# A change to a kernel

A Trainium2 kernel in raw Bass. Each change is traced through the code before it is run; then its result is given, and at the end why.

## The inputs

From the reference program:

~~~python
D_MODEL = 1024
BATCH = 1
SEQ = 256
DEPTH = 2
N_MIXERS = 2
N_GLA_LAYERS = (DEPTH + 1) // 2
N_ATTN_LAYERS = DEPTH // 2
GRID_W = 64
GLA_HEADS = 4
GLA_KEY_DIM = D_MODEL // 2
GLA_VAL_DIM = D_MODEL
GLA_DK = GLA_KEY_DIM // GLA_HEADS
GLA_DV = GLA_VAL_DIM // GLA_HEADS
GLA_GATE_RANK = 16
GLA_GATE_NORMALIZER = 16.0
GLA_CHUNK = 64
GLA_IN_DIM = 2 * GLA_KEY_DIM + 2 * GLA_VAL_DIM + 2 * GLA_GATE_RANK
ATTN_HEAD_DIM = 128
ATTN_Q_HEADS = D_MODEL // ATTN_HEAD_DIM
ATTN_KV_HEADS = 2
ATTN_GROUP = ATTN_Q_HEADS // ATTN_KV_HEADS
ATTN_QKV_DIM = (ATTN_Q_HEADS + 2 * ATTN_KV_HEADS) * ATTN_HEAD_DIM
QUERY_BLOCK = 128
ROPE_THETA = 10000.0
ROPE_PAIRS_PER_AXIS = ATTN_HEAD_DIM // 4
D_FF = 2816
CONV_WIDTH = 3
NORM_EPS = 1e-6
DEPTH_2 = 1
D_CONV = 1024
CONV_WIDTH_2 = 31
RWKV_HEAD = 64
RWKV_HEADS = D_MODEL // RWKV_HEAD
D_RWKV = RWKV_HEADS * RWKV_HEAD
DECAY_LORA = 64
AAA_LORA = 64
TS_WIDTH = 3 * D_RWKV + DECAY_LORA + AAA_LORA
RMS_EPS = 1e-6
LN_EPS = 1e-5
def setup_inputs(seed=0):
    out = dict(first_inputs(seed))
    for name, value in second_inputs(seed + 1).items():
        if name != "x":
            out[name + "_2"] = value
    return out
def setup_inputs(seed=0):
    import zlib
    import numpy as np
    out = dict(_drawn_inputs(seed))
    spreads = {}
    factors = {'norm_mix': 4.296,
     'norm_ffn': 5.729,
     'gla_b_gate_f': 2.891,
     'gla_b_gate_b': 2.954,
     'gla_norm': 8.0,
     'attn_q_norm': 23.378,
     'attn_k_norm': 28.658,
     'ffn_b_conv': 5.969,
     'ada_b_2': 8.0,
     'norm_g_2': 3.24,
     'conv_b_2': 64.0,
     'conv_ln_g_2': 64.0,
     'conv_ln_b_2': 64.0,
     'rwkv_w2_2': 64.0,
     'rwkv_a0_2': 8.0,
     'rwkv_a2_2': 3.282,
     'rwkv_k_k_2': 64.0,
     'rwkv_k_a_2': 8.0,
     'rwkv_gn_g_2': 52.12,
     'rwkv_gn_b_2': 64.0}
    for name, (base, spread) in spreads.items():
        noise = np.random.default_rng([zlib.crc32(name.encode()), seed]).standard_normal(out[name].shape)
        drawn = base * np.exp(spread * noise) if base else spread * noise
        out[name] = __import__('jax').numpy.asarray(drawn.astype(out[name].dtype))
    for name, factor in factors.items():
        out[name] = (out[name] * factor).astype(out[name].dtype)
    return out
~~~

## The kernel

This version passes the check below. Parts that the changes do not touch are left out, as marked.

~~~python
from contextlib import ExitStack
import numpy as np
import concourse.bass as bass
from concourse import mybir
F32 = mybir.dt.float32
F32R = mybir.dt.float32r
I32 = mybir.dt.int32
ALU = mybir.AluOpType
ACT = mybir.ActivationFunctionType
AX_X = mybir.AxisListType.X
P = 128
D = 1024
T = 256
KT = D // P
FF = 2816
FI = FF // 256
CH = 64
NC = T // CH
GH_ = 4
QH, KVH = 8, 2
RING = 3
# ... lines 22 to 25 left out
DECAY = -float(np.exp(np.float32(-0.5)))
# ... lines 27 to 50 left out
LAST = [_item for _s in range(-3, 9) for _item in STEP_BLOCKS[_s]]
PLACE = {_item: N_L3 + _i for _i, _item in enumerate(LAST)}
NAME_AT = {_n: _item for _item, _n in PLACE.items()}
N_COUT, N_ROUT, N_OUT = (PLACE[_name, 0] for _name in ("cout", "rout", "out"))
N_END = N_L3 + len(LAST)
QKV_ORDER = (4, 5, 0, 1, 2, 3)
def bank_of(n):
    if N_GIN + 8 <= n < N_GOUT:
        return 1
    if N_AOUT <= n < N_F1:
        return 5 + (n - N_AOUT) % RING
    if N_ROUT <= n < N_ROUT + 2:
        return 4 + n - N_ROUT
    return n % RING if n < N_L3 else n % 2
# ... lines 65 to 82 left out
NCST = _at
def constants():
# ... lines 85 to 104 left out
    src = s % CH
# ... lines 106 to 119 left out
        self.eng, self.sem, self.n, self.turn = eng, sem, 0, None
# ... lines 121 to 137 left out
def program(nc, a, out):
    with ExitStack() as ctx:
# ... lines 140 to 142 left out
        def sem(name):
            if name not in sems:
                sems[name] = ctx.enter_context(nc.semaphore(name))
            return sems[name]
        X = sb("x", [P, KT, T])
        HF = sb("hf", [P, KT, T])
        xh_at = nc.sbuf_base + -nc.sbuf_base % 32
        XH, XL = sb("xh", [P, KT, T], F32R), sb("xl", [P, KT, T], F32R)
        XB = nc.alloc_sbuf_tensor_at("x_returned", [P, KT, T], F32, offset=xh_at)[:]
# ... lines 152 to 156 left out
        WH = sb("wh", [P, RING, KT, BW], F32R)
        WL = sb("wl", [P, RING, KT, BW], F32R)
# ... lines 159 to 171 left out
        C = sb("consts", [P, NCST])
        U = sb("u", [P, 2, 2, T + 2])
        RS = sb("rs", [P, T])
        small = sb("small", [P, 64])
        mod = sb("mod", [P, 32])
# ... lines 177 to 179 left out
        eps_rms, eps_ln, eps_gn, half_ln = (C[:, NCST - 4 + j:NCST - 3 + j] for j in range(4))
        PS = [ctx.enter_context(nc.psum_tensor(f"bank{i}", [P, 512], F32))[:] for i in range(4)]
# ... lines 182 to 186 left out
        def vec(name, j=0, n=1):
            return V[:, COL[name] + j:COL[name] + j + n]
        ident, ones, blk, rot = cst("ident"), cst("ones"), cst("blk"), cst("rot")
# ... lines 190 to 197 left out
        w_hi_ready, w_lo_ready, block_done = sem("w_hi_ready"), sem("w_lo_ready"), sem("block_done")
        evacuated = sem("evacuated")
        out_added = sem("out_added")
        consts_landed = sem("consts_landed")
        def split_hi(act, n, i=0):
            act.wait_ge(raw_landed[n % RING], 16 * (n // RING + 1) + 16 * i)
            if n >= RING:
                act.wait_ge(block_done, n - RING + 1 + RING * i)
            nc.scalar.activation(WH[:, n % RING, :, :], RAW[:, n % RING, :, :], ACT.Copy)\
                .then_inc(w_hi_ready, 1)
        def split_lo(eng, n, i=0):
            eng.wait_ge(w_hi_ready, n + 1 + RING * i)
            eng.tensor_tensor(WL[:, n % RING, :, :], RAW[:, n % RING, :, :],
                              WH[:, n % RING, :, :].bitcast(F32), ALU.subtract).then_inc(w_lo_ready, 1)
        def load(sp, n, src, i=0):
            if n >= RING:
                sp.wait_ge(w_lo_ready, n - RING + 1 + RING * i)
# ... lines 215 to 217 left out
            sp.dma_start(dst, src).then_inc(raw_landed[n % RING], 16)
        def split_hi_half(act, n, half):
            if half == 0:
                act.wait_ge(raw_landed[n % RING], 16 * (n // RING + 1))
                act.wait_ge(block_done, n - RING + 1)
# ... lines 223 to 226 left out
        def split_lo_half(dve, n, half):
# ... lines 228 to 232 left out
            if half:
                ins.then_inc(w_lo_ready, 1)
        def cols(w, c0):
            return w[:, c0:c0 + BW].rearrange("(k p) n -> p k n", p=P)
        def three(ps, wh, wl, xh, xl, start, stop, moving_weights=False):
            if moving_weights:
                nc.tensor.matmul(ps, xh, wh, start=start, stop=False)
                nc.tensor.matmul(ps, xh, wl, start=False, stop=False)
                return nc.tensor.matmul(ps, xl, wh, start=False, stop=stop)
            nc.tensor.matmul(ps, wh, xh, start=start, stop=False)
            nc.tensor.matmul(ps, wh, xl, start=False, stop=False)
            return nc.tensor.matmul(ps, wl, xh, start=False, stop=stop)
        def product(pe, n, bank, xh, xl, i=0, moving_weights=False, ready=None, between_halves=None):
            pe.wait_ge(w_lo_ready, n + 1 + RING * i)
            s = n % RING
            for m in range(2):
                ps = PS[bank][:, m * T:(m + 1) * T]
# ... lines 250 to 261 left out
            last.then_inc(block_done, 1)
# ... lines 263 to 276 left out
        def _(sp):
            sp.dma_start(X[:, :, :], a["x"]).then_inc(sem("x_landed"), 16)
            sp.dma_start(C[:, :], a["consts"]).then_inc(consts_landed, 16)
            sp.dma_start(V[:, :], a["vecs"]).then_inc(consts_landed, 16)
# ... lines 281 to 283 left out
            sp.dma_start(w_up[:, 0, :], a["gla_w_gate_up_f"]).then_inc(sem("rank_landed"), 16)
            sp.dma_start(w_up[:, 1, :], a["gla_w_gate_up_b"]).then_inc(sem("rank_landed"), 16)
# ... lines 286 to 290 left out
            def mlp(layer, n0):
                up, down = a["ffn_w_up"][layer], a["ffn_w_down"][layer]
                down_b = down.rearrange("(i k p) n -> i p k n", k=2, p=P)
                load(sp, n0, cols(up, 0))
                load(sp, n0 + 1, cols(up, FF))
                with sp.Fori(0, FI - 1) as i:
                    def upc(first):
                        return up[:, bass.ds(i * BW + (first + BW), BW)].rearrange("(k p) n -> p k n", p=P)
                    load(sp, n0 + 2, upc(0), i)
                    load(sp, n0 + 3, upc(FF), i)
                    load(sp, n0 + 4, down[bass.ds(i * BW, BW), :].rearrange("(k p) (c n) -> p k c n", p=P, n=BW), i)
                load(sp, n0 + 3 * FI - 1, down[(FI - 1) * BW:FF, :].rearrange("(k p) (c n) -> p k c n", p=P, n=BW))
            mlp(0, N_F0)
            for j, part in enumerate(QKV_ORDER):
                load(sp, N_QKV + j, cols(a["attn_w_qkv"], part * BW))
            columns(a["attn_w_out"], N_AOUT, 0, 4)
            mlp(1, N_F1)
            sp.wait_ge(sem("attn_split"), QH)
            sp.dma_start(w_lora, w_in[:, 6 * D:6 * D + P].rearrange("(k p) n -> p k n", p=P))\
                .then_inc(sem("lora_landed"), 16)
            sp.dma_start(w2a2[0:64, :], a["rwkv_w2_2"]).then_inc(sem("lora_landed"), 16)
            sp.dma_start(w2a2[64:128, :], a["rwkv_a2_2"]).then_inc(sem("lora_landed"), 16)
            sources = {"val": (w_in, 0), "gate": (w_in, D), "og": (w_in, 2 * D), "r": (w_in, 3 * D),
                       "k": (w_in, 4 * D), "v": (w_in, 5 * D), "rog": (w_in, 6 * D + P),
                       "gc": (w_in, 7 * D + P), "gr": (w_in, 8 * D + P), "cout": (a["w_conv_out_2"], 0),
                       "rout": (a["w_rwkv_out_2"], 0), "out": (a["w_out_2"], 0)}
            for n in range(N_L3, N_END):
                name, j = NAME_AT[n]
                w, c0 = sources[name]
                load(sp, n, cols(w, c0 + j * BW))
                if (name, j) == ("val", 0):
                    sp.wait_ge(sem("normed"), 20)
                    sp.dma_start(a["x_aside"], X[:, :, :]).then_inc(sem("x_aside_stored"), 16)
                if (name, j) == ("cout", 3):
# ... lines 325 to 333 stand in the diff
        LA = tiles(24, 8)
        QD, KI, KE = tiles(32, 8), tiles(40, 8), tiles(48, 8)
        TMP8 = tiles(56, 8)
        OT = tiles(56, 8)
        SF = [tiles(24, 3), tiles(0, 3)]
        SBK = [tiles(27, 3), flat(3, 3).rearrange("p (a t) -> p a t", a=3)]
        KET = [flat(30, 2), flat(6, 2)]
        ATT = sb("att", [P, 2, P])
        ATTS = [ATT, HF[:, 6, :].rearrange("p (a t) -> p a t", a=2)]
        GSQ = [HF[:, 2 * h:2 * h + 2, :] for h in range(3)] + [tiles(44, 2)]
# ... lines 344 to 355 left out
        QK_AT = (8, 0, 2, 4, 6)
# ... lines 357 to 376 left out
        ST, RHS = ATT[:, 0, 0:64], ATT[:, 1, 0:64]
        GNS = w_r[:, :, :].rearrange("p k n -> p (k n)")
        LORA = RS
        HEADS = (slice(0, 64), slice(64, 128))
        ACROSS = ((HEADS[0], HEADS[1]), (HEADS[1], HEADS[0]))
        YM = X
        GC = V_
        U31 = flat(55, 9)[:, 0:KT * (T + 30)].rearrange("p (k t) -> p k t", k=KT)
        S8 = tiles(55, 8)
# ... lines 386 to 391 stand in the diff
        ada_v = a["ada_w_2"].rearrange("(k p) n -> p k n", p=P)
        @block.gpsimd
        def _(pool):
            pool.wait_ge(sem("rms_split"), 4)
            pool.wait_ge(sem("gla_out_split"), 2)
            for k in range(KT):
                if k >= 2:
                    pool.wait_ge(sem("ada_summed"), k - 1)
                pool.dma_start(ada_ring[k % 2], ada_v[:, k, :]).then_inc(sem(f"ada_landed{k % 2}"), 16)
# ... lines 401 to 405 left out
        def put_blocks(s, names, last=24):
# ... lines 407 to 418 left out
        for q, item in enumerate((("hi", N_ROUT + 2, 0), ("hi", N_ROUT + 2, 1), ("lo", N_ROUT + 2, 0),
                                  ("lo", N_ROUT + 2, 1))):
# ... lines 421 to 433 left out
        def _(pe):
            def sums(i):
                for g in range(4):
                    pe.wait_ge(sem("squares_ready"), 4 * i + g + 1)
                    for k in (2 * g, 2 * g + 1):
                        last = nc.tensor.matmul(PS[3][:, 0:T], ones, HF[:, k, :], start=k == 0, stop=k == KT - 1)
                last.then_inc(sem("square_sums"), 1)
            def early_product(i, n, bank):
                eh, el = EARLY[i]
                pe.wait_ge(w_lo_ready, n + 1)
                s = n % RING
                for m in range(2):
                    for k in range(KT):
# ... lines 447 to 450 left out
                        if m == 0 and k % 2:
                            pe.wait_ge(sem("squares_ready"), 4 * i + k // 2 + 1)
                            for kk in (k - 1, k):
                                summed = nc.tensor.matmul(PS[3][:, 0:T], ones, HF[:, kk, :], start=kk == 0,
                                                          stop=kk == KT - 1)
                            if k == KT - 1:
                                summed.then_inc(sem("square_sums"), 1)
                last.then_inc(block_done, 1)
            def out_projection(n0, a0, xh, xl, ready=None):
                for j in range(4):
                    if j >= RING:
                        pe.wait_ge(out_added, a0 + j - RING + 1)
                    product(pe, n0 + j, bank_of(n0 + j), xh, xl, ready=None if j else ready)
            def mlp(layer, n0, e0):
# ... lines 465 to 473 left out
                def down(n, s, i=0, first=False, last=False):
                    pe.wait_ge(w_lo_ready, n + 1 + RING * i)
                    pe.wait_ge(sem("hidden_split"), g0 + s + 1 + i)
                    wh = WH[:, n % RING, :, :].rearrange("p (k c) n -> p k (c n)", k=2)
                    wl = WL[:, n % RING, :, :].rearrange("p (k c) n -> p k (c n)", k=2)
                    for k in range(2):
                        for m in range(KT):
                            ps = PS[4 + m // 2][:, (m % 2) * T:(m % 2 + 1) * T]
# ... lines 482 to 484 left out
                            nc.tensor.matmul(ps, wh[:, k, ms], GH[:, k, :], start=start, stop=False,
                                             skip_group_check=True)
                            nc.tensor.matmul(ps, wh[:, k, ms], GL[:, k, :], start=False, stop=False,
                                             skip_group_check=True)
                            ins = nc.tensor.matmul(ps, wl[:, k, ms], GH[:, k, :], start=False, stop=stop,
                                                   skip_group_check=True)
                            if stop and m in (1, 3, 5):
                                ins.then_inc(sem("down_summed"), 1)
                    ins.then_inc(block_done, 1)
                if layer == 0:
                    pe.wait_ge(out_added, 3)
# ... lines 496 to 510 left out
            def ada(k):
                pe.wait_ge(sem(f"ada_landed{k % 2}"), 16 * (k // 2 + 1))
                if k == 0:
                    pe.wait_ge(sem("silu_c_ready"), 1)
                    pe.wait_ge(sem("rstd_ready"), 2)
# ... lines 516 to 595 left out
            def gla_gate(j, m):
                n = N_GIN + 8 + j
                if m == 0:
                    pe.wait_ge(w_lo_ready, n + 1)
# ... lines 600 to 604 left out
                if m:
                    last.then_inc(block_done, 1)
# ... lines 607 to 647 left out
            for j in range(6):
# ... lines 649 to 653 left out
                elif j == 1:
                    pe.wait_ge(sem("rstd_ready"), 3)
# ... lines 656 to 688 left out
            def out_part(j, half):
                n = N_AOUT + j
                if half == 0:
                    pe.wait_ge(w_lo_ready, n + 1)
                    if j == RING:
                        pe.wait_ge(out_added, 5)
                for k in range(4 * half, 4 * half + 4):
                    for m in range(2):
                        ps = PS[bank_of(n)][:, m * T:(m + 1) * T]
                        wh, wl = (w[:, n % RING, k, m * P:(m + 1) * P] for w in (WH, WL))
                        if j == 0 or half == 0:
                            pe.wait_ge(sem("attn_split"), k + 1)
                        nc.tensor.matmul(ps, wh, GH[:, k, :], start=k == 0 and m == 0, stop=False,
                                         skip_group_check=True)
                        nc.tensor.matmul(ps, wh, GL[:, k, :], start=False, stop=False, skip_group_check=True)
                        last = nc.tensor.matmul(ps, wl, GH[:, k, :], start=False, stop=k == KT - 1,
                                                skip_group_check=True)
                if half:
                    last.then_inc(block_done, 1)
# ... lines 708 to 740 left out
            def lora():
                pe.wait_ge(sem("lora_landed"), 48)
                for k in range(KT):
                    last = nc.tensor.matmul(PS[3][:, 0:T], w_lora[:, k, :], HF[:, k, :], start=k == 0, stop=k == KT - 1)
                last.then_inc(sem("lora_rows"), 1)
            def bank_freed(n):
                if n < N_L3 + 2:
                    return
                if N_ROUT <= n < N_ROUT + 2:
                    pe.wait_ge(sem("inverse_ready"), 8)
                    return
                m = max(k for k in range(N_L3, n) if bank_of(k) == bank_of(n))
                if m < N_COUT:
                    pe.wait_ge(evacuated, taken(m))
                elif m < N_ROUT:
                    pe.wait_ge(sem("cout_used"), m - N_COUT + 1)
                elif m < N_OUT:
                    pe.wait_ge(sem("rout_used"), m - N_ROUT + 1)
                else:
                    pe.wait_ge(out_added, 8 + m - N_OUT + 1)
            def operands(n, m, k):
                s, ms = n % RING, slice(m * P, (m + 1) * P)
                hi, lo = {"cout": (CYH, CYL), "rout": (YH, XL), "out": (GH, GL)}.get(NAME_AT[n][0], (XH, XL))
                return (PS[bank_of(n)][:, m * T:(m + 1) * T], WH[:, s, k, ms], WL[:, s, k, ms], hi[:, k, :],
                        lo[:, k, :])
            def unit(n, u):
                if u == 0:
                    pe.wait_ge(w_lo_ready, n + 1)
                    bank_freed(n)
                m = u // 4
                for k in (2 * (u % 4), 2 * (u % 4) + 1):
                    if n == N_L3 and m == 0 and k % 2 == 0:
# ... lines 773 to 780 stand in the diff
            def rout_part(j, k):
                n = N_ROUT + j
                if k == 0:
                    pe.wait_ge(w_lo_ready, n + 1)
                    bank_freed(n)
                pe.wait_ge(sem("rwkv_split"), k + 1)
                for m in range(2):
                    ps, wh, wl, xh, xl = operands(n, m, k)
                    nc.tensor.matmul(ps, wh, xh, start=k == 0 and m == 0, stop=False, skip_group_check=True)
                    nc.tensor.matmul(ps, wh, xl, start=False, stop=False, skip_group_check=True)
                    last = nc.tensor.matmul(ps, wl, xh, start=False, stop=k == KT - 1, skip_group_check=True)
                if k == KT - 1:
                    last.then_inc(block_done, 1)
            def whole(n):
                for u in range(8):
                    unit(n, u)
            def ln(step):
                if step == 0:
                    pe.wait_ge(sem("conv_done"), 1)
                    pe.wait_ge(sem("gn_rstd"), 5)
                    for g in range(KT):
                        last = nc.tensor.matmul(PS[2][:, 0:T], ones, CONV[:, g, :], start=g == 0, stop=g == KT - 1)
                    last.then_inc(sem("ln_sums"), 1)
                if step == 3:
                    pe.wait_ge(sem("ln_squares"), 1)
                    for g in range(KT):
                        last = nc.tensor.matmul(PS[2][:, 0:T], ones, S8[:, g, :], start=g == 0, stop=g == KT - 1)
# ... lines 808 to 850 left out
            def middle(p, r):
                sc = SC[p % 2]
                if r == 0:
# ... lines 854 to 857 left out
                    for x, name in enumerate(("scores_b", "scores_k")):
                        for c in range(NC):
                            for rows in HEADS:
                                ps = PS[4 + x][rows, :].rearrange("p (y c t) -> p y c t", y=2, c=NC)
# ... lines 862 to 864 left out
                elif r == 1:
# ... lines 866 to 878 left out
                    for rows, other in ACROSS:
                        nc.tensor.matmul(PS[4][other, 0:T], ident[rows, rows], XT0[rows, :], start=True, stop=False,
                                         skip_group_check=True)
# ... lines 882 to 916 left out
            def chain(p, r):
# ... lines 918 to 920 left out
                if hop == 0:
# ... lines 922 to 937 left out
                    if c:
                        for rows in HEADS:
                            nc.tensor.matmul(PS[7][rows, oc], ST[rows, :], kr[rows, 1, c, :], start=False, stop=False,
                                             skip_group_check=True)
# ... lines 942 to 949 left out
                else:
# ... lines 951 to 955 left out
                    if c < NC - 1:
                        for x in range(2):
                            for rows in HEADS:
                                last = nc.tensor.matmul(PS[3][rows, 128:192], TK[p % 2][rows, c, x, :],
                                                        uv[x][rows, c, :], start=x == 0, stop=x == 1,
                                                        skip_group_check=True)
                        last.then_inc(sem("update_summed"), 1)
                    for x in range(2):
                        for rows in HEADS:
                            last = nc.tensor.matmul(PS[7][rows, oc], uv[x][rows, c, :], sc[x][rows, 1, c, :],
                                                    start=c == 0 and x == 0, stop=x == 1, skip_group_check=True)
# ... lines 967 to 969 left out
            whole(N_L3)
            lora()
            whole(N_L3 + 1)
            whole(N_L3 + 2)
            for s in range(-2, 9):
                for r in range(12):
                    if r == 2 and 0 <= s + 1 < 8:
                        turn_v(s + 1)
                    if 0 <= s < 8:
                        chain(s, r)
                    if 0 <= s + 1 < 8:
                        middle(s + 1, r)
                    slot(s, r)
                    if s + 2 < 8:
# ... lines 984 to 994 stand in the diff
            def ck(ap):
                return ap.rearrange("p (c t) -> p c t", c=NC)
            def logs_and_exps():
                nc.scalar.preload_act_table_set("natural_log_exp_and_others")
            def rsqrt(dst, sums, scale, eps, name):
                ch.step(nc.scalar.activation(dst, sums, ACT.Ln, scale=scale, bias=eps))
                nc.scalar.activation(dst, dst, ACT.Exp, scale=-0.5).then_inc(sem(name), 1)
            def squares(i, src=X):
                for g in range(4):
                    if i:
                        act.wait_ge(sem("x_ready"), 4 * (i - 1) + g + 1)
                    nc.scalar.activation(HF[:, 2 * g:2 * g + 2, :], src[:, 2 * g:2 * g + 2, :], ACT.Square)\
                        .then_inc(sem("squares_ready"), 1)
            def early(i, w):
                for g in range(4):
                    act.wait_ge(sem("x_ready"), 4 * (i - 1) + g + 1)
                    for k in (2 * g, 2 * g + 1):
                        ins = nc.scalar.activation(EARLY[i][0][:, k, :], X[:, k, :], ACT.Identity, scale=vec(*w(k)))
                    ins.then_inc(sem("early_hi"), 1)
                    nc.scalar.activation(HF[:, 2 * g:2 * g + 2, :], X[:, 2 * g:2 * g + 2, :], ACT.Square)\
                        .then_inc(sem("squares_ready"), 1)
            def norm_split(i, last=False, then=None):
                logs_and_exps()
                act.wait_ge(sem("square_sums"), i + 1)
                rsqrt(RS, PS[3][:, 0:T], 1.0 / D, eps_rms, "rstd_ready")
                if last:
                    return
                if then is not None:
                    split_hi(act, then)
                for g in range(4):
                    act.wait_ge(sem("normed"), 4 * i + g + 1)
                    nc.scalar.activation(XH[:, 2 * g:2 * g + 2, :], HF[:, 2 * g:2 * g + 2, :], ACT.Copy)\
                        .then_inc(sem("rms_hi"), 1)
            def take(n, j, e0, dst, func=ACT.Copy, scale=1.0):
                if n + 2 < N_END:
                    split_hi(act, n + 2)
                act.wait_ge(block_done, n + 1)
                src = PS[bank_of(n)][:, :].rearrange("p (m t) -> p m t", m=2)
                nc.scalar.activation(dst, src, func, scale=scale).then_inc(evacuated, 1)
# ... lines 1034 to 1040 left out
            def hidden_copy(g0, s, n, i=0):
                act.wait_ge(sem("hidden_ready"), g0 + s + 1 + i)
                nc.scalar.activation(GH[:, 0:2, :], HID, ACT.Copy).then_inc(sem("hidden_hi"), 1)
            def mlp(layer, n0):
                g0 = layer * FI
                def take_val(n, s, i=0):
                    act.wait_ge(block_done, n + 1 + RING * i)
                    if s:
                        act.wait_ge(sem("val_convolved"), g0 + s + i)
                    nc.scalar.activation(U[:, 0, :, 1:T + 1], PS[0][:, :].rearrange("p (m t) -> p m t", m=2),
                                         ACT.Copy).then_inc(evacuated, 1)
                def take_gate(n, s, i=0):
                    act.wait_ge(block_done, n + 1 + RING * i)
                    if s:
                        act.wait_ge(sem("gate_convolved"), g0 + s + i)
                    nc.scalar.activation(U[:, 1, :, 1:T + 1], PS[1][:, :].rearrange("p (m t) -> p m t", m=2),
                                         ACT.Copy).then_inc(evacuated, 1)
# ... lines 1058 to 1060 left out
                with act.Fori(0, FI - 1) as i:
# ... lines 1062 to 1064 left out
                    act.wait_ge(block_done, n0 + 2 + RING * i)
# ... lines 1066 to 1070 left out
                act.wait_ge(block_done, n0 + 3 * FI - 1)
# ... lines 1072 to 1078 left out
            nc.scalar.activation(small[:, 0:8], vec("c_2", 0, 8), ACT.Silu).then_inc(sem("silu_c_ready"), 1)
# ... lines 1080 to 1098 left out
            nc.scalar.activation(QD, HF, ACT.Exp, scale=1.0 / 16).then_inc(sem("gla_exps"), 1)
            nc.scalar.activation(KI, HF, ACT.Exp, scale=-1.0 / 16).then_inc(sem("gla_exps"), 1)
# ... lines 1101 to 1105 left out
            nc.scalar.activation(KE, KE, ACT.Exp, scale=1.0 / 16).then_inc(sem("gla_exps"), 1)
            for j in range(4):
                take(N_GIN + 4 + j, j, E_GIN, VT[:, :, j * 256:(j + 1) * 256])
            def turn_taken(h):
# ... lines 1110 to 1114 left out
                nc.scalar.activation(KET[h % 2], PS[4][:, :], ACT.Copy).then_inc(sem("ket_taken"), 1)
            turn_taken(0)
            for h in range(GH_):
# ... lines 1118 to 1121 left out
                act.wait_ge(block_done, n + 1)
# ... lines 1123 to 1125 left out
                nc.scalar.activation(OT[:, 2 * h:2 * h + 2, :], PS[0][:, :].rearrange("p (v t) -> p v t", v=2),
                                     ACT.Copy).then_inc(sem("gla_out_taken"), 1)
# ... lines 1128 to 1131 left out
                nc.scalar.activation(GSQ[h], o, ACT.Square).then_inc(sem("gla_squares"), 1)
# ... lines 1133 to 1146 left out
            nc.scalar.activation(ada_rows[0], PS[2][:, :], ACT.Copy).then_inc(sem("ada_rows_ready"), 1)
            nc.scalar.activation(ada_rows[1][0:64, :], PS[3][0:64, :], ACT.Copy).then_inc(sem("ada_rows_ready"), 1)
            early(2, lambda k: ("norm_mix", 8 + k))
            norm_split(2)
            def qk_square(e):
                x = QK[:, QK_AT[e]:QK_AT[e] + 2, :]
                act.wait_ge(evacuated, E_QKV + (e + 2 if e else 1))
                nc.scalar.activation(SQ10[:, 2 * e:2 * e + 2, :], x, ACT.Square).then_inc(sem("qk_squares"), 1)
            def qk_rsqrt(*groups):
                for e in groups:
                    act.wait_ge(sem("qk_square_sums"), e + 1)
                    ch.done(nc.scalar.activation(SQ10[:, 2 * e:2 * e + 2, :],
                                                 PS[3 + e][:, :].rearrange("p (m t) -> p m t", m=2), ACT.Ln,
                                                 scale=1.0 / P, bias=eps_rms))
                for e in groups:
                    ch.all()
                    nc.scalar.activation(SQ10[:, 2 * e:2 * e + 2, :], SQ10[:, 2 * e:2 * e + 2, :], ACT.Exp,
                                         scale=-0.5).then_inc(sem("qk_rstd"), 1)
            for j in range(6):
# ... lines 1166 to 1168 left out
                elif j == 1:
                    split_hi(act, n + 2)
                    act.wait_ge(block_done, n + 1)
                    act.wait_ge(sem("rstd_columns"), 1)
                    act.wait_ge(evacuated, E_QKV + 1)
                    for tt in range(2):
                        last = nc.scalar.activation(VA[:, tt, :], PS[bank_of(n)][:, tt * T:(tt + 1) * T], ACT.Identity,
                                                    scale=small[:, 52 + tt:53 + tt])
# ... lines 1177 to 1191 left out
            def out_hi(h):
                act.wait_ge(sem("attn_out"), h + 1)
                nc.scalar.activation(GH[:, h, :], PS[0][:, 0:T], ACT.Copy).then_inc(sem("attn_hi"), 1)
            for h in range(QH):
# ... lines 1196 to 1198 left out
                for tt in range(2):
                    last = nc.scalar.activation(PR[h % 2][:, tt, :], PS[3 + h % 2][:, tt * T:(tt + 1) * T], ACT.Exp,
                                                bias=small[:, 44 + 2 * (h % 2) + tt:45 + 2 * (h % 2) + tt],
                                                scale=float(P) ** -0.5,
# ... lines 1203 to 1224 left out
            nc.scalar.activation(U[:, 1, 0, 1:T + 1], PS[3][:, 0:T], ACT.Copy).then_inc(sem("lora_taken"), 1)
            act.wait_ge(sem("lora_shifted"), 1)
            nc.scalar.activation(LORA[0:64, :], LORA[0:64, :], ACT.Tanh).then_inc(sem("lora_ready"), 1)
            def split_hi_whole(n):
                split_hi_half(act, n, 0)
                split_hi_half(act, n, 1)
# ... lines 1231 to 1235 left out
            def take_block(n):
                name, j = NAME_AT[n]
                js = slice(2 * j, 2 * j + 2)
                if n >= N_COUT:
                    return
                act.wait_ge(block_done, n + 1)
                ps = PS[bank_of(n)][:, :].rearrange("p (m t) -> p m t", m=2)
# ... lines 1243 to 1249 left out
                elif name in "rkv":
# ... lines 1251 to 1258 left out
                    for m in range(2):
                        last = nc.scalar.activation(RKV[:, first + m, :], ps[:, m, :], ACT.Identity,
                                                    scale=MU1[:, first + m:first + m + 1])
                    last.then_inc(evacuated, 1)
                elif name == "val":
                    act.wait_ge(sem("u31_zeroed"), 1)
                    nc.scalar.activation(U31[:, js, 30:], ps, ACT.Copy).then_inc(evacuated, 1)
                elif name == "rog":
# ... lines 1267 to 1269 left out
                    nc.scalar.activation(ROG[j % 2], ps, ACT.Silu).then_inc(evacuated, 1)
                elif name == "gr":
                    act.wait_ge(sem("x_aside_stored"), 16)
                    table(name)
                    nc.scalar.activation(YM[:, js, :], ps, ACT.Sigmoid).then_inc(evacuated, 1)
                elif name == "gc":
# ... lines 1276 to 1278 left out
                    nc.scalar.activation(GC[:, js, :], ps, ACT.Sigmoid).then_inc(evacuated, 1)
            def ln(step):
                if step == 2:
                    act.wait_ge(sem("conv_centred"), 1)
                    nc.scalar.activation(S8, CONV, ACT.Square).then_inc(sem("ln_squares"), 1)
# ... lines 1284 to 1306 left out
            def rwkv_y_hi(p):
                act.wait_ge(sem("rwkv_y"), p + 1)
                nc.scalar.activation(YH[:, p, :], R_[:, p, :], ACT.Copy).then_inc(sem("rwkv_y_hi"), 1)
            def front(p, r):
# ... lines 1311 to 1329 left out
                elif r == 6:
# ... lines 1331 to 1334 left out
                    nc.scalar.activation(BKA[:, 1, :, :, :].rearrange("p e c t -> p (e c t)"), flat(33, 2), ACT.Exp,
                                         scale=-DECAY).then_inc(sem("bk_exps"), 1)
# ... lines 1337 to 1341 left out
            def gn(p, r):
                if r == 8:
# ... lines 1344 to 1346 left out
                    nc.scalar.activation(GNS, R_[:, p, :], ACT.Square).then_inc(sem("gn_squares"), 1)
# ... lines 1348 to 1357 left out
            def middle(p, r):
# ... lines 1359 to 1365 left out
                elif r % 2 == 1:
                    lev = r // 2 - 1
                    act.wait_ge(sem("x_summed"), 6 * p + lev + 2)
                    if lev < 4:
                        nc.scalar.activation(XX.rearrange("p (a t) -> p a t", a=2), PSX[:, :, 0:T], ACT.Copy)\
                            .then_inc(sem("x_inv_ready"), 1)
                    else:
                        nc.scalar.activation(XTF[p % 2], PS[4][:, 0:T], ACT.Copy).then_inc(sem("inverse_ready"), 1)
            def chain(p, r):
                c, hop = divmod(r, 3)
                if hop == 0:
                    act.wait_ge(sem("rhs_summed"), 4 * p + c + 1)
                    nc.scalar.activation(RHS, PS[3][:, 0:64], ACT.Copy).then_inc(sem("rhs_ready"), 1)
                elif hop == 1:
                    act.wait_ge(sem("u_summed"), 4 * p + c + 1)
                    nc.scalar.activation(UU[:, c, :], PS[3][:, 64:128], ACT.Copy).then_inc(sem("u_ready"), 1)
                elif c == NC - 1:
                    act.wait_ge(sem("rwkv_out_summed"), p + 1)
                    nc.scalar.activation(R_[:, p, :], PS[7][:, 0:T], ACT.Copy).then_inc(sem("o_taken"), 1)
# ... lines 1385 to 1388 left out
            for s in range(-2, 9):
                for r in range(12):
                    if 0 <= s < 8:
                        chain(s, r)
                    if r == 2 and 0 <= s + 1 < 8:
                        turned_v(s + 1)
                    if 0 <= s + 1 < 8:
                        middle(s + 1, r)
                    slot(s, r)
                    if s + 2 < 8:
                        front(s + 2, r)
                    if 1 <= s:
                        gn(s - 1, r + 6 if s == 8 else r)
# ... lines 1402 to 1415 stand in the diff
            v = nc.vector
            def spread(ap, shape):
                return ap.broadcast_to(shape)
            def norm(i, w, modulate=False, last=False, src=X, first_weights=False, between=None):
                dve.wait_ge(sem("rstd_ready"), i + 1)
                def low(g):
                    gs = slice(2 * g, 2 * g + 2)
                    dve.wait_ge(sem("rms_hi"), 4 * i + g + 1)
                    v.tensor_tensor(XL[:, gs, :], HF[:, gs, :], XH[:, gs, :].bitcast(F32), ALU.subtract)\
                        .then_inc(sem("rms_split"), 1)
                for g in range(4):
                    for k in (2 * g, 2 * g + 1):
                        ins = v.scalar_tensor_tensor(HF[:, k, :], src[:, k, :], vec(*w(k)), RS[:, :], ALU.mult, ALU.mult)
                    if modulate:
                        ch.step(ins)
                        for k in (2 * g, 2 * g + 1):
                            ins = v.tensor_scalar(HF[:, k, :], HF[:, k, :], mod[:, 24 + k:25 + k], mod[:, k:k + 1],
                                                  ALU.mult, ALU.add)
                    ins.then_inc(sem("normed"), 1)
                    if g == 1 and first_weights:
                        lo(0)
                    if g and not last:
                        low(g - 1)
                    if between and g == 1:
                        between()
                if not last:
                    low(3)
# ... lines 1443 to 1449 left out
            def times_rstd(dst, bank):
                v.tensor_tensor(dst, PS[bank][:, :].rearrange("p (m t) -> p m t", m=2),
                                spread(RS.unsqueeze(1), [P, 2, T]), ALU.mult).then_inc(evacuated, 1)
# ... lines 1453 to 1455 left out
            def add_projection(n0, a0, dst, early, lo_from=0):
                for j in range(4):
                    if j >= lo_from:
                        lo(n0 + j + 2)
                    dve.wait_ge(block_done, n0 + j + 1)
                    ps = PS[bank_of(n0 + j)][:, :].rearrange("p (m t) -> p m t", m=2)
                    d = dst[:, 2 * j:2 * j + 2, :]
                    v.tensor_tensor(d, d, ps, ALU.add).then_inc(out_added, 1)
                    dve.wait_ge(out_added, a0 + j + 1)
                    dve.sem_inc(sem("x_ready"), 1)
# ... lines 1466 to 1468 left out
            def first_val(n0):
                dve.wait_ge(block_done, n0 + 1)
                times_rstd(U[:, 0, :, 1:T + 1], 2)
            def mlp(layer, n0, e0, early=None):
# ... lines 1473 to 1502 left out
                dve.wait_ge(block_done, n0 + 2)
# ... lines 1504 to 1519 left out
                for q in range(4):
                    if q < 3:
                        dve.wait_ge(sem("down_summed"), 3 * layer + q + 1)
                    else:
                        dve.wait_ge(block_done, n0 + 3 * FI)
                    x = X[:, 2 * q:2 * q + 2, :]
                    v.tensor_tensor(x, x, PS[4 + q][:, :].rearrange("p (m t) -> p m t", m=2), ALU.add)\
                        .then_inc(sem("x_ready"), 1)
# ... lines 1528 to 1534 left out
            dve.sem_inc(sem("u_zeroed"), 1)
# ... lines 1536 to 1626 left out
            def first_keys():
                dve.wait_ge(block_done, N_QKV + 1)
# ... lines 1629 to 1632 left out
            def qk_norm(*groups):
                for e in groups:
                    gs = slice(QK_AT[e], QK_AT[e] + 2)
# ... lines 1636 to 1638 left out
            def rope(*groups):
                for e in groups:
                    gs = slice(QK_AT[e], QK_AT[e] + 2)
# ... lines 1642 to 1702 left out
            v.tensor_scalar(MU1, vec("rwkv_mu_2", 0, 25), -1.0, 1.0, ALU.mult, ALU.add).then_inc(sem("mu_ready"), 1)
# ... lines 1704 to 1713 left out
            def use_block(n):
                name, j = NAME_AT[n]
                js = slice(2 * j, 2 * j + 2)
# ... lines 1717 to 1728 left out
                elif name == "og":
# ... lines 1730 to 1735 left out
                    dve.sem_inc(sem("conv_y"), 1)
                elif name == "cout":
                    dve.wait_ge(block_done, n + 1)
                    v.tensor_tensor(GC[:, js, :], GC[:, js, :], PS[bank_of(n)][:, :].rearrange("p (m t) -> p m t", m=2),
                                    ALU.mult).then_inc(sem("cout_used"), 1)
# ... lines 1741 to 1745 left out
            def taps(first, last):
# ... lines 1747 to 1760 left out
                if last == TAPS:
                    ch.all()
                    dve.sem_inc(sem("conv_done"), 1)
# ... lines 1764 to 1776 left out
            def slot(s, r):
                for item in between.get((s, r), ()):
# ... lines 1779 to 1782 left out
                    elif item[0] == "conv_y_lo":
                        js = slice(2 * item[1], 2 * item[1] + 2)
# ... lines 1785 to 1861 left out
            def chain(p, r):
                c, hop = divmod(r, 3)
                if hop == 2 and c < NC - 1:
# ... lines 1865 to 1867 left out
                    else:
                        ins = v.scalar_tensor_tensor(ST, ST, DECR[:, p % 3, c:c + 1], PS[3][:, 128:192],
                                                     ALU.mult, ALU.add)
# ... lines 1871 to 1874 left out
            for s in range(-2, 9):
                for r in range(12):
# ... lines 1877 to 1881 left out
                    if s + 2 < 8:
                        front(s + 2, r)
                    if 1 <= s:
                        gn(s - 1, r + 6 if s == 8 else r)
                    if (s, r) == (7, 4):
                        dve.wait_ge(block_done, N_COUT)
                        rwkv_y_lo(0, 6)
                    if (s, r) == (8, 1):
                        rwkv_y_lo(6, 7)
            rwkv_y_lo(7, 8)
# ... lines 1892 to 1900 stand in the diff
                v.tensor_tensor(YM[:, js, :], YM[:, js, :], PS[bank_of(n)][:, :].rearrange("p (m t) -> p m t", m=2),
# ... lines 1902 to 1925 stand in the diff
    import concourse.bacc as bacc
    from concourse.bass_utils import run_bass_kernel_spmd as run
    x = np.asarray(inputs["x"])
    arrays = {
        "in_x": np.ascontiguousarray(x[0].T.reshape(KT, P, T).transpose(1, 0, 2)),
        "in_vecs": np.ascontiguousarray(
            np.concatenate([np.asarray(inputs[n]).reshape(-1, P) for n, _ in VECS], axis=0).T),
        "in_consts": constants(),
    }
# ... lines 1935 to 1946 left out
    return np.ascontiguousarray(y.transpose(1, 0, 2).reshape(D, T).T)[None]
~~~

## The check

Each version is built for the chip and then run in the instruction-level simulator with its race detector on. The run must end, and the outputs must be finite and agree with the reference within bounds. A version can fail by a data race, a semaphore race, a deadlock, NaN or inf, wrong values, a read of memory that it has not written, or a refusal by the build. The simulator fills memory that was never written with NaN and refuses most reads of bytes that still belong to an earlier tile.

## Change 1, to the kernel above

~~~diff
--- before.py
+++ after.py
@@ -325,9 +325,10 @@
                     sp.wait_ge(block_done, N_COUT)
                     sp.wait_ge(sem("x_aside_stored"), 16)
                     sp.dma_start(XB, a["x_aside"]).then_inc(sem("x_back"), 16)
-            sp.wait_ge(sem("result_ready"), 1)
-            sp.dma_start(out, HF[:, :, :]).then_inc(sem("result_stored"), 16)
-            sp.wait_ge(sem("result_stored"), 16)
+            for g in range(4):
+                sp.wait_ge(sem("result_pairs"), g + 1)
+                sp.dma_start(out[:, 2 * g:2 * g + 2, :], HF[:, 2 * g:2 * g + 2, :]).then_inc(sem("result_stored"), 16)
+            sp.wait_ge(sem("result_stored"), 64)
         Q, K = tiles(0, 4), tiles(4, 4)
         VT = BIG[:, 1, :, :].rearrange("p (a b) t -> p a (b t)", a=2)
         SG = tiles(16, 8)
@@ -386,6 +387,7 @@
         CONV = HF
         GT = sb("gate_tiles", [P, 2, 2, T])
         TAPS = 31 * KT
+        OUT_LAST = (PS[bank_of(N_OUT + 3)][:, 0:T], PS[4][:, 0:T])
         ada_ring = [flat(40 + 12 * h, 12) for h in range(2)]
         ada_rows = [flat(40 + 2 * h, 2) for h in range(2)]
         sc_col = small[:, 0:8]
@@ -773,8 +775,6 @@
                         pe.wait_ge(sem("rms_split"), 16 + k // 2 + 1)
                     if n == N_COUT and m == 0 and k % 2 == 0:
                         pe.wait_ge(sem("conv_y_split"), k // 2 + 1)
-                    if n == N_OUT and m == 0 and k % 2 == 0:
-                        pe.wait_ge(sem("m_split"), k // 2 + 1)
                     last = three(*operands(n, m, k), k == 0, k == KT - 1)
                 if u == 7:
                     last.then_inc(block_done, 1)
@@ -984,11 +984,40 @@
                         front(s + 2, r)
                     if 1 <= s:
                         gn(s - 1, r + 6 if s == 8 else r)
+            def out_first(n):
+                pe.wait_ge(w_lo_ready, n + 1)
+                bank_freed(n)
+                for k in range(KT):
+                    if k % 2 == 0:
+                        pe.wait_ge(sem("m_split"), k // 2 + 1)
+                    for m in range(2):
+                        ps, wh, wl, xh, xl = operands(n, m, k)
+                        nc.tensor.matmul(ps, wh, xh, start=k == 0 and m == 0, stop=False, skip_group_check=True)
+                        nc.tensor.matmul(ps, wh, xl, start=False, stop=False, skip_group_check=True)
+                        last = nc.tensor.matmul(ps, wl, xh, start=False, stop=k == KT - 1, skip_group_check=True)
+                last.then_inc(block_done, 1)
+            def out_last(n):
+                pe.wait_ge(w_lo_ready, n + 1)
+                bank_freed(n)
+                for m in range(2):
+                    for k in range(KT):
+                        ps, wh, wl, xh, xl = operands(n, m, k)
+                        last = three(OUT_LAST[m], wh, wl, xh, xl, k == 0, k == KT - 1)
+                    last.then_inc(sem("out_last"), 1)
+            def final_sums():
+                for k in range(KT):
+                    pe.wait_ge(sem("final_squares"), k + 1)
+                    last = nc.tensor.matmul(PS[3][:, 0:T], ones, HF[:, k, :], start=k == 0, stop=k == KT - 1)
+                last.then_inc(sem("square_sums"), 1)
             for j in range(2):
                 rout_part(j, KT - 1)
-            for n in range(N_ROUT + 2, N_END):
-                whole(n)
-            sums(5)
+            whole(N_ROUT + 2)
+            whole(N_ROUT + 3)
+            out_first(N_OUT)
+            whole(N_OUT + 1)
+            whole(N_OUT + 2)
+            out_last(N_OUT + 3)
+            final_sums()
         @block.scalar
         def _(act):
             ch = Chain(act, sem("act_steps"))
@@ -1402,14 +1431,29 @@
                     if 2 <= s and r == 0:
                         rwkv_y_hi(s - 2)
             rwkv_y_hi(7)
-            split_hi_whole(N_ROUT + 3)
-            for j in range(4):
+            def m_hi(j):
                 act.wait_ge(sem("m_ready"), j + 1)
                 nc.scalar.activation(GH[:, 2 * j:2 * j + 2, :], YM[:, 2 * j:2 * j + 2, :], ACT.Copy)\
                     .then_inc(sem("m_hi"), 1)
-                split_hi_whole(N_OUT + j)
-            squares(5, XB)
-            norm_split(5, last=True)
+            split_hi_whole(N_ROUT + 3)
+            m_hi(0)
+            m_hi(1)
+            split_hi_whole(N_OUT)
+            split_hi_whole(N_OUT + 1)
+            m_hi(2)
+            m_hi(3)
+            split_hi_whole(N_OUT + 2)
+            split_hi_whole(N_OUT + 3)
+            logs_and_exps()
+            for k in range(KT):
+                act.wait_ge(sem("x_final"), k + 1)
+                nc.scalar.activation(HF[:, k, :], XB[:, k, :], ACT.Square).then_inc(sem("final_squares"), 1)
+                if k < KT - 1:
+                    nc.scalar.activation(XB[:, k, :], XB[:, k, :], ACT.Identity, scale=vec("final_g_2", k))
+            nc.scalar.activation(XB[:, KT - 1, :], XB[:, KT - 1, :], ACT.Identity, scale=vec("final_g_2", KT - 1))\
+                .then_inc(sem("x_weighted"), 1)
+            act.wait_ge(sem("square_sums"), 6)
+            rsqrt(RS, PS[3][:, 0:T], 1.0 / D, eps_rms, "rstd_ready")
         @block.vector
         def _(dve):
             ch = Chain(dve, sem("dve_steps"))
@@ -1892,9 +1936,7 @@
             def split_lo_whole(n):
                 split_lo_half(dve, n, 0)
                 split_lo_half(dve, n, 1)
-            dve.wait_ge(sem("cout_used"), 4)
-            split_lo_whole(N_ROUT + 3)
-            for j in range(4):
+            def mix(j):
                 n, js = PLACE["rout", j], slice(2 * j, 2 * j + 2)
                 dve.wait_ge(evacuated, taken(PLACE["gr", j]))
                 dve.wait_ge(block_done, n + 1)
@@ -1902,24 +1944,47 @@
                                 ALU.mult).then_inc(sem("rout_used"), 1)
                 dve.wait_ge(sem("rout_used"), j + 1)
                 v.tensor_tensor(YM[:, js, :], YM[:, js, :], GC[:, js, :], ALU.add).then_inc(sem("m_ready"), 1)
+            def m_lo(j):
+                js = slice(2 * j, 2 * j + 2)
                 dve.wait_ge(sem("m_hi"), j + 1)
                 v.tensor_tensor(GL[:, js, :], YM[:, js, :], GH[:, js, :].bitcast(F32), ALU.subtract)\
                     .then_inc(sem("m_split"), 1)
-                split_lo_whole(N_OUT + j)
+            dve.wait_ge(sem("cout_used"), 4)
+            mix(0)
+            mix(1)
+            split_lo_whole(N_ROUT + 3)
+            m_lo(0)
+            m_lo(1)
+            split_lo_whole(N_OUT)
+            mix(2)
+            split_lo_whole(N_OUT + 1)
+            mix(3)
+            m_lo(2)
+            m_lo(3)
+            split_lo_whole(N_OUT + 2)
+            split_lo_whole(N_OUT + 3)
             dve.wait_ge(sem("x_back"), 16)
             for j in range(4):
                 n = PLACE["out", j]
-                dve.wait_ge(block_done, n + 1)
+                if j < 3:
+                    dve.wait_ge(block_done, n + 1)
                 for m in range(2):
                     k = 2 * j + m
-                    ins = v.scalar_tensor_tensor(XB[:, k, :], PS[bank_of(n)][:, m * T:(m + 1) * T],
-                                                 mod[:, 16 + k:17 + k], XB[:, k, :], ALU.mult, ALU.add)
-                ins.then_inc(out_added, 1)
-                dve.wait_ge(out_added, 8 + j + 1)
-                dve.sem_inc(sem("x_ready"), 1)
-            norm(5, lambda k: ("final_g_2", k), last=True, src=XB)
-            dve.wait_ge(sem("normed"), 24)
-            dve.sem_inc(sem("result_ready"), 1)
+                    if j == 3:
+                        dve.wait_ge(sem("out_last"), m + 1)
+                    summed = OUT_LAST[m] if j == 3 else PS[bank_of(n)][:, m * T:(m + 1) * T]
+                    ins = v.scalar_tensor_tensor(XB[:, k, :], summed, mod[:, 16 + k:17 + k], XB[:, k, :],
+                                                 ALU.mult, ALU.add)
+                    ins.then_inc(sem("x_final"), 1)
+                if j < 2:
+                    dve.wait_ge(sem("x_final"), 2 * j + 2)
+                    dve.sem_inc(out_added, 1)
+            dve.wait_ge(sem("x_weighted"), 1)
+            dve.wait_ge(sem("rstd_ready"), 6)
+            for g in range(4):
+                gs = slice(2 * g, 2 * g + 2)
+                v.tensor_tensor(HF[:, gs, :], XB[:, gs, :], spread(RS.unsqueeze(1), [P, 2, T]), ALU.mult)\
+                    .then_inc(sem("result_pairs"), 1)
 _WEIGHTS = ["gla_w_in", "gla_w_gate_up_f", "gla_w_gate_up_b", "gla_w_out", "attn_w_qkv", "attn_w_out", "ada_w_2",
             "w_in_2", "w_conv_out_2", "rwkv_w2_2", "rwkv_a2_2", "w_rwkv_out_2", "w_out_2"]
 def kernel(**inputs):
~~~

### Trace

1. Hunks in order.
 - SP: one `result_ready` store becomes four stores of HF pairs gated by `result_pairs`; `result_stored` is awaited at 64.
 - `OUT_LAST` names cols 0:T of bank_of(N_OUT+3) and of bank 4.
 - `unit`: the `m_split` wait for N_OUT goes.
 - PE tail: `out_first`, `out_last` and `final_sums` replace the loop and `sums(5)`. Semaphores are `out_last`, `final_squares`, `square_sums`.
 - ACT tail: `m_hi` calls are reordered among the splits. Squares go to HF per k, XB is weighted in place, then `rsqrt`. Semaphores are `x_final`, `x_weighted`.
 - DVE: `mix` and `m_lo` are separated and reordered.
 - DVE: XB sums increment `x_final`, `out_added` moves to `sem_inc` for j<2, and the final product goes from XB and RS to HF.

2. Numbering. Let R=N_ROUT and O=N_OUT=R+4, since the old `range(N_ROUT + 2, N_END)` covered rout 2, 3 and out 0..3. R and R+1 use banks 4 and 5, the rest use parity. Call a the bank of R+2, O, O+2 and b the bank of R+3, O+1, O+3. So OUT_LAST is bank b and bank 4, both 256 fp32 wide.

3. Can the new orders deadlock? A hi split of n needs `block_done >= n-2`.
 - First trips: DVE `mix(0)` and `mix(1)` need `block_done` R+1 and R+2, which PE gives through `rout_part(j, KT - 1)` after `rwkv_split` 8. `rwkv_y_lo(7, 8)` is issued before the mixes, so it is available.
 - ACT hi(R+3) needs block R. DVE lo(R+3) follows. `m_hi(0)` and `m_hi(1)` need `m_ready` 1 and 2, already coming; `m_lo(0)` and `m_lo(1)` follow.
 - Middle: hi(O) needs `block_done` R+2. hi(O+1) needs R+3, that is block R+2, whose halves were split in the slots. DVE lo(O), `mix(2)` (block R+2), lo(O+1), `mix(3)` (block R+3, whose lo is done) all proceed.
 - `m_hi(2)` and `m_hi(3)` need `m_ready` 3 and 4; `m_lo(2)` and `m_lo(3)` take `m_split` to 4.
 - Last: hi(O+2) needs block R+3. hi(O+3) needs block O, so PE `out_first` must finish. It needs w_lo O+1, `rout_used` 3 and `m_split` 4, all issued by DVE before lo(O+3). No cycle.
 - SP loads: O+3 needs `w_lo_ready` O+1, met by lo(O). Lines 215 to 217 are left out, and those waits are not altered.

4. The tail of PE. O+1 needs `rout_used` 4. O+2 has m=O, so `out_added >= 9`. O+3 has m=O+1, so `out_added >= 10`. The count enters at 8, as the removed line `dve.wait_ge(out_added, 8 + j + 1)` shows. DVE adds one after `x_final` 2 and one after `x_final` 4, giving exactly 9 and 10. j=0 and j=1 wait only for `block_done` O+1 and O+2. The increments for j=2 and 3 were dropped, and no block follows to need 11 or 12.

5. `out_last` drops the `block_done` increment of O+3. Does anything wait for it? DVE skips that wait under `if j < 3`, and no split or load goes past O+3. j=3 waits `out_last` 1, then 2. These increments come from PE matmuls, which complete in program order.

6. Is bank 4 free at `out_last` m=1? Its last block is rout 0, read in `mix(0)`; DVE then waits `rout_used` 1 before anything later. PE has waited for `out_added` 10, raised by DVE after that. The inverse copy from PS[4] precedes rout 0 through `inverse_ready` 8. `bank_freed` looks only at bank b, but its wait covers bank 4 too.

7. PSUM collisions. DVE j=0 reads a while PE may write O+1 in b. j=1 reads b while O+2 writes a, after 9. j=2 reads a while PE writes b or 4. j=3 m=0 reads b while PE is in 4; m=1 reads 4 while PE goes to PS[3]. `mix(3)` reads b while `out_first` writes a, and O+1 waits for `rout_used` 4. PS[3] is written by PE only after `final_squares` 1 and read by ACT after `square_sums`. All pairs lie on different banks or are ordered.

8. Accumulation bits. `out_first` interleaves both column halves of bank a. With `start=k == 0 and m == 0`, the only clear is the first matmul; m=1's first matmul finds its bits clear and overwrites, as the Trainium skill's PSUM page allows for disjoint columns. In `out_last` each m has its own bank, with start at k==0. `final_sums` starts once. Sums are right.

9. Removed `m_split` wait: units O+1, O+2 and `out_last` read GH and GL with no such wait. `out_first` on the same engine waited for 4 at k=6, which covers them.

10. GH and GL timing. `m_hi(1)` used to follow hi(O), which waited `block_done` R+2; `m_ready` 2 comes from `mix(1)`, which waits for the same value. `m_hi(2)` and `m_hi(3)` inherit R+3 and R+4 likewise. No pair is written with an earlier guarantee. `m_lo` reads YM after `m_hi`, which itself followed `m_ready`.

11. XB. DVE writes XB[k] and increments `x_final`; ACT waits k+1, squares XB[k] to HF[k], then weights XB[k] in place. The square reads unweighted data, so the mean is right. The in-place write follows a read by the preceding ACT instruction, with no wait. Could it overtake? ScalarE is strict FIFO, and both stream the same 256 elements in the same order, so on the chip the write likely trails the read; whether the race detector accepts the pair without a wait is open. The measured hazard on the skill's VectorE page is read-after-write, and here no ACT instruction reads the weighted XB. DVE's next sums touch other k. At the end DVE waits `x_weighted`, set by the last ACT weighting behind all the others.

12. HF. Squares overwrite HF[0] only after `x_final` 1, which follows `block_done` O+1; the old guard for pair 0 was the same block. Pairs 1 to 3 also follow their own out block. The final DVE writes follow `rstd_ready` 6, hence `square_sums` 6, hence PE's last read of the squares. The count is 6 because norms 0..4 gave 5. `rsqrt` keeps its `ch.step` between Ln and Exp.

13. Tables and operands. `logs_and_exps()` now precedes the squares. Identity is a filler; Square already runs after that preload in `qk_square`. `scale=vec(...)` is a [P,1] pointer as in `early`, and `final_g_2` was already read through `vec`. The RS broadcast has the form of `times_rstd`.

14. Stores. SP waits `result_pairs` g+1, incremented by each DVE product, then moves a disjoint pair. `out` matched HF as [P,8,T], so the slice is legal. Only the full 64 is awaited, so sharing `result_stored` is harmless. Five semaphore names are added and one goes; the total cannot be formed from the printed lines. `squares_ready`, `x_ready` and `normed` end lower, but the printed late waits (`normed` 20) are met earlier.

15. Weighing. No wait lacks its increment, and the arithmetic is x·g·rstd as before. The riskiest access is the write of OUT_LAST[1] in bank 4, closed by `pe.wait_ge(out_added, 8 + m - N_OUT + 1)` behind DVE's `rout_used` wait. Second is the ACT in-place weighting, which has no wait. The forecast is a pass.

Verdict before the run: it passes the check (chance of passing: 88 in 100).

### Result

The version passed the check. It also gave the right result on a Trainium2 chip.

## Why change 1 passed

A near version failed with a data race:

~~~text
PsumBankConflict: PSUM bank conflict (core 0): DVE READ(bank1) and the earlier PE WRITE(bank1) both use PSUM bank 1, partitions 0-31, and nothing orders them: the earlier instruction is PE instruction #8855 and engine DVE is only synchronized with PE instructions through #8836.
Prior Instruction I-8880 :  PE Matmult out=[dt.float32@bank1_set+256:[[512, 128], [1, 256]]] in=[dt.float32r@gh_50_set+1536:[[2048, 128], [1, 256]], dt.float32r@wh_set+3712:[[6144, 128], [1, 128]]] start_tensor_calc=False stop_tensor_calc=False tile_size=(128, 128) tile_position=(0, 0) 
[cut]
~~~

From that version to this one:

~~~diff
--- before.py
+++ after.py
@@ -388,4 +388,5 @@
         GT = sb("gate_tiles", [P, 2, 2, T])
         TAPS = 31 * KT
+        OUT_LAST = (PS[bank_of(N_OUT + 3)][:, 0:T], PS[4][:, 0:T])
         ada_ring = [flat(40 + 12 * h, 12) for h in range(2)]
         ada_rows = [flat(40 + 2 * h, 2) for h in range(2)]
@@ -1001,5 +1002,6 @@
                 for m in range(2):
                     for k in range(KT):
-                        last = three(*operands(n, m, k), k == 0, k == KT - 1)
+                        ps, wh, wl, xh, xl = operands(n, m, k)
+                        last = three(OUT_LAST[m], wh, wl, xh, xl, k == 0, k == KT - 1)
                     last.then_inc(sem("out_last"), 1)
             def final_sums():
@@ -1448,6 +1450,6 @@
                 nc.scalar.activation(HF[:, k, :], XB[:, k, :], ACT.Square).then_inc(sem("final_squares"), 1)
                 if k < KT - 1:
-                    nc.scalar.activation(XB[:, k, :], XB[:, k, :], ACT.Copy, scale=vec("final_g_2", k))
-            nc.scalar.activation(XB[:, KT - 1, :], XB[:, KT - 1, :], ACT.Copy, scale=vec("final_g_2", KT - 1))\
+                    nc.scalar.activation(XB[:, k, :], XB[:, k, :], ACT.Identity, scale=vec("final_g_2", k))
+            nc.scalar.activation(XB[:, KT - 1, :], XB[:, KT - 1, :], ACT.Identity, scale=vec("final_g_2", KT - 1))\
                 .then_inc(sem("x_weighted"), 1)
             act.wait_ge(sem("square_sums"), 6)
@@ -1971,6 +1973,7 @@
                     if j == 3:
                         dve.wait_ge(sem("out_last"), m + 1)
-                    ins = v.scalar_tensor_tensor(XB[:, k, :], PS[bank_of(n)][:, m * T:(m + 1) * T],
-                                                 mod[:, 16 + k:17 + k], XB[:, k, :], ALU.mult, ALU.add)
+                    summed = OUT_LAST[m] if j == 3 else PS[bank_of(n)][:, m * T:(m + 1) * T]
+                    ins = v.scalar_tensor_tensor(XB[:, k, :], summed, mod[:, 16 + k:17 + k], XB[:, k, :],
+                                                 ALU.mult, ALU.add)
                     ins.then_inc(sem("x_final"), 1)
                 if j < 2:
~~~

The easiest place to break is the last out block. PE signals `out_last` after each column half, and DVE then reads the m=0 half while PE is still computing m=1. `OUT_LAST = (PS[bank_of(N_OUT + 3)][:, 0:T], PS[4][:, 0:T])` puts the two halves in different banks. Bank 4 is free by then. Its rout 0 result is read in `mix(0)`, DVE waits for `rout_used`, and PE's `out_added` 10 wait in `bank_freed` comes later.

The near version wrote both halves through `operands`, in one bank. Its message shows the effect. A PE Matmult writes `bank1_set+256`, which is the second half, while DVE reads bank 1. DVE is ordered with PE only through #8836, and the write is #8855. The `out_last` wait of 1 covers only the m=0 half, so DVE's read of columns 0:T meets PE in the same bank at other columns.

The deciding rule comes from the message and from the PSUM page of the Trainium skill: two engines may not use one bank and quadrant unordered, even at disjoint columns. The lines that differ include a change of `ACT.Copy` to `ACT.Identity`. The message says nothing of it, and its separate effect was not run.

The trace in hindsight. The forecast was right. Step 7 decided it: "j=3 m=0 reads b while PE is in 4", supported by step 6 on when bank 4 is free. Step 12 has false words: "Pairs 1 to 3 also follow their own out block". Pair 3's k=6 square follows `x_final` 7, which needs only `out_last` 1, half of block N_OUT+3. PE reads GH and GL there, not HF, so nothing breaks. Step 3 left lines 215 to 217 open, and step 14 could not total the semaphores; the passing build and run settle both for this version. The in-place weighting of step 11 gave right results in the simulator and on the chip.

To carry over. When a block's completion signal is split so that another engine may read its first half early, check that the half still being written lies in a different PSUM bank, and that this second bank's last reader is ordered before the write.
